# A change to a kernel

A Trainium2 kernel in raw Bass. Each change is traced through the code before it is run; then its result is given, and at the end why.

## The inputs

From the reference program:

~~~python
D_MODEL = 2048
BATCH = 1
SEQ = 256
DEPTH = 1
MIX_WIDTH = D_MODEL
GROUP_DIM = 128
CONV_WIDTH = MIX_WIDTH // 2
GM_WIDTH = MIX_WIDTH - CONV_WIDTH
CONV_GROUPS = CONV_WIDTH // GROUP_DIM
GM_HEADS = GM_WIDTH // GROUP_DIM
CONV_K = 3
CHUNK = 128
D_FF = 256 * math.ceil(8 * D_MODEL / 3 / 256)
N_MEM = 256
XA_HEADS = 4
XA_HEAD_DIM = D_MODEL // XA_HEADS
IN_COLS = 3 * CONV_WIDTH + 2 * GM_WIDTH
EPS = 1e-6
kernel_name = "hybrid_conv_gmlp_macaron_xattn"
_drawn_inputs = setup_inputs
def setup_inputs(seed: int = 0) -> dict:
    key = jax.random.key(seed)
    ks = jax.random.split(key, 32)
    f32 = jnp.float32
    def w(k, shape, fan_in):
        return jax.random.normal(k, shape, f32) * (fan_in ** -0.5)
    def gain(k, shape):
        return 1.0 + 0.1 * jax.random.normal(k, shape, f32)
    L = DEPTH
    return {
        "x": jax.random.normal(ks[0], (BATCH, SEQ, D_MODEL), f32),
        "mem": jax.random.normal(ks[1], (BATCH, N_MEM, D_MODEL), f32),
        "g_ffn1": gain(ks[2], (L, D_MODEL)),
        "w_ffn1_in": w(ks[3], (L, D_MODEL, 2 * D_FF), D_MODEL),
        "w_ffn1_out": w(ks[4], (L, D_FF, D_MODEL), D_FF),
        "g_mix": gain(ks[5], (L, D_MODEL)),
        "w_mix_in": w(ks[6], (L, D_MODEL, IN_COLS), D_MODEL),
        "conv_w": w(ks[7], (L, CONV_K, CONV_WIDTH), CONV_K),
        "conv_b": 0.01 * jax.random.normal(ks[8], (L, CONV_WIDTH), f32),
        "g_gm_v": gain(ks[9], (L, GM_WIDTH)),
        "w_spatial": w(ks[10], (L, GM_HEADS, CHUNK, CHUNK), CHUNK),
        "b_spatial": 1.0 + 0.1 * jax.random.normal(ks[11], (L, GM_HEADS, CHUNK), f32),
        "w_mix_out": w(ks[12], (L, MIX_WIDTH, D_MODEL), MIX_WIDTH),
        "g_xattn": gain(ks[13], (L, D_MODEL)),
        "g_mem": gain(ks[14], (L, D_MODEL)),
        "w_xq": w(ks[15], (L, D_MODEL, D_MODEL), D_MODEL),
        "w_xk": w(ks[16], (L, D_MODEL, D_MODEL), D_MODEL),
        "w_xv": w(ks[17], (L, D_MODEL, D_MODEL), D_MODEL),
        "w_xo": w(ks[18], (L, D_MODEL, D_MODEL), D_MODEL),
        "g_ffn2": gain(ks[19], (L, D_MODEL)),
        "w_ffn2_in": w(ks[20], (L, D_MODEL, 2 * D_FF), D_MODEL),
        "w_ffn2_out": w(ks[21], (L, D_FF, D_MODEL), D_FF),
        "g_final": gain(ks[22], (D_MODEL,)),
    }
def setup_inputs(seed=0):
    import zlib
    import numpy as np
    out = dict(_drawn_inputs(seed))
    spreads = {}
    factors = {'conv_b': 8.0, 'g_xattn': 8.0, 'g_mem': 5.592, 'g_ffn2': 7.575}
    for name, (base, spread) in spreads.items():
        noise = np.random.default_rng([zlib.crc32(name.encode()), seed]).standard_normal(out[name].shape)
        drawn = base * np.exp(spread * noise) if base else spread * noise
        out[name] = __import__('jax').numpy.asarray(drawn.astype(out[name].dtype))
    for name, factor in factors.items():
        out[name] = (out[name] * factor).astype(out[name].dtype)
    return out
~~~

## The kernel

This version passes the check below. Parts that the changes do not touch are left out, as marked.

~~~python
from contextlib import ExitStack
import concourse.bass as bass
from concourse import mybir
ALU = mybir.AluOpType
ACT = mybir.ActivationFunctionType
AX_X = mybir.AxisListType.X
F32 = mybir.dt.float32
F32R = mybir.dt.float32r
P = 128
TOK = 2
SEQ = TOK * P
Q = 32
BLK = 512
GW = 2 * BLK
SETW = 4 * BLK
RAW = 7
RING = 5
LATE = 13
EPS = 1e-6
XA_HEADS = 4
X_PARTS = ((0, 2), (2, 4), (4, 8), (8, 12), (12, 16))
def starts(steps):
    at, n = {}, 0
    for name, k in steps:
        at[name] = n
        n += k
    return at
def build(nc, x, mem, g_ffn1, w_ffn1_in, w_ffn1_out, g_mix, w_mix_in, conv_w, conv_b, g_gm_v, w_spatial, b_spatial,
          w_mix_out, g_xattn, g_mem, w_xq, w_xk, w_xv, w_xo, g_ffn2, w_ffn2_in, w_ffn2_out, g_final, out):
    D = x.shape[2]
    KD = D // P
    FF = w_ffn1_out.shape[1]
    KF = FF // P
    FG = FF // BLK
    HEADS = w_spatial.shape[1]
    HALF = GW // P
    HD = D // XA_HEADS
    DT = HD // P
    SCALE = float(HD) ** -0.5
# ... lines 40 to 45 left out
    UNITS = dict(groups)
    SET = {name: i % 2 for i, (name, _) in enumerate(groups)}
    def done(group):
        return UNIT0[group] + UNITS[group]
    pool_units = [*range(UNIT0["mix_out0"] + 1, done("mix_out1"), 2), *range(UNIT0["q0"] + 5, UNIT0["q0"] + 13, 2)]
    LOW = {}
# ... lines 52 to 55 left out
    TURN = starts([("x0", 4), ("x1", 4)] + f1 + [("ffn1_out0", 4), ("ffn1_out1", 4), ("H", 4), ("B", 4),
                  ("U", 4), ("mix_out0", 4), ("mix_out1", 4), ("q0", 4), ("q1", 4),
                  ("k0", 4), ("p0", 2), ("k1", 4), ("p1", 2), ("xo0", 4), ("xo1", 4)] + f2)
    HI = starts([("x0", 4), ("x1", 4)] + f1 + [("ffn1_out0", 4), ("ffn1_out1", 4), ("U", 4), ("mix_out0", 4),
                ("mix_out1", 4), ("q0", 4), ("q1", 4), ("k0", 4), ("p0", 2), ("k1", 4),
                ("p1", 2), ("pv0", 4), ("pv1", 4), ("xo0", 4), ("xo1", 4)] + f2)
    TAKEN = starts([("x0", 4), ("x1", 4)] + f1 + [("ffn1_out0", 4), ("ffn1_out1", 4), ("U", 4),
                   ("mix_out0", 4), ("mix_out1", 4), ("q0", 4), ("q1", 4), ("k0", 4),
                   ("p0", 2), ("k1", 4), ("p1", 2), ("pv0", 4), ("pv1", 4), ("xo0", 4), ("xo1", 4)] + f2)
    STAGED = starts([(f"ffn1_in{g}", 2) for g in range(FG)] + [(n, 2) for n in (
        "ffn1_out0", "ffn1_out1", "H", "B", "U", "mix_out0", "mix_out1", "q0", "q1", "k0", "k1", "xo0", "xo1")]
        + [(f"ffn2_in{g}", 2) for g in range(FG)] + [("ffn2_out0", 2), ("ffn2_out1", 2 * TOK)])
    SQUARED = starts([(n, 2) for n in ("x0", "x1", "ffn1_out0", "ffn1_out1", "mix_out0", "mix_out1", "mem0", "mem1",
                                       "xo0", "xo1", "ffn2_out0")] + [("ffn2_out1", 2 * TOK)])
    NORM = starts([(n, 1) for n in ("x", "ffn1", "v", "mix", "mem", "xo", "final0", "final1")])
    BASE = (nc.sbuf_base + 31) // 32 * 32
    KB = 1024
    PITCH = 256
    place = {"at": BASE}
    def lane(at, to):
        return at + (to - at) % PITCH
    def put(name, shape, dt, at=None):
        size = 4
        for s in shape[1:]:
            size *= s
        if at is None:
            at = place["at"]
            place["at"] = at + (size + 31) // 32 * 32
        return nc.alloc_sbuf_tensor_at(name, shape, dt, offset=at)
    h = put("h", [P, TOK, D], F32)
    LANE = place["at"] % PITCH
    xT_hi = put("xT_hi", [P, KD, SEQ], F32R)
    xT_lo = put("xT_lo", [P, KD, SEQ], F32R)
    loads = lane(place["at"], LANE)
    raw = put("raw", [P, RAW, GW], F32)
    w_lo = put("w_lo", [P, RAW, GW], F32R, at=loads)
    w_hi = put("w_hi", [P, RING, GW], F32R)
    stage = put("stage", [P, TOK, GW], F32)
    scratch = put("scratch", [P, GW], F32)
    ident = put("ident", [P, P], F32)
# ... lines 96 to 138 left out
    ROW = starts([(n, k) for n, _, k in vectors])
    NROWS = sum(k for _, _, k in vectors)
    def col(name, k):
        return cols[:, ROW[name] + k:ROW[name] + k + 1]
    with ExitStack() as ctx:
        def sem(name):
            return ctx.enter_context(nc.semaphore(name))
        ps = ctx.enter_context(nc.psum_tensor("ps", [P, 2 * SETW], F32))
        def bank(s, c0, n):
            return ps[:, s * SETW + c0:s * SETW + c0 + n]
        raw_loaded = [sem(f"raw_loaded{i}") for i in range(RAW)]
        hi_ready = sem("hi_ready")
        lo_ready = sem("lo_ready")
        lo_pool = sem("lo_pool")
        unit_used = sem("unit_used")
        staged = sem("staged")
        turned = sem("turned")
        hi_taken = sem("hi_taken")
        taken = sem("taken")
        silu_ready = sem("silu_ready")
        squared = sem("squared")
        ms_ready = sem("ms_ready")
        root_ready = sem("root_ready")
        rstd_ready = sem("rstd_ready")
        dve_step = sem("dve_step")
        act_step = sem("act_step")
        x_loaded = [sem(f"x_loaded{i}") for i in range(len(X_PARTS))]
        first_half = sem("first_half")
        gain_loaded = sem("gain_loaded")
        rows_loaded = sem("rows_loaded")
        gv_loaded = sem("gv_loaded")
        ws_loaded = sem("ws_loaded")
        mem_loaded = sem("mem_loaded")
        gfin_loaded = sem("gfin_loaded")
        ident_zero = sem("ident_zero")
        ident_ready = sem("ident_ready")
        ws_masked = sem("ws_masked")
        ws_turned = sem("ws_turned")
        mem_turned = sem("mem_turned")
        mem_hi = sem("mem_hi")
        mem_split = sem("mem_split")
        rows_turned = sem("rows_turned")
        cols_ready = sem("cols_ready")
        c_taken = sem("c_taken")
# ... lines 183 to 203 left out
        block = ctx.enter_context(nc.Block())
        def ffn_in_src(w, col0):
            v = w[0].rearrange("(k p) (s n) -> k p s n", p=P, s=2)
            return lambda k: v[k][:, :, bass.ds(col0, BLK)]
        def cols_src(w, col0):
            v = w[0].rearrange("(k p) n -> k p n", p=P)
            return lambda k: v[k][:, col0:col0 + GW]
        @block.sync
        def _(sp):
            def load_units(src, unit0, n, k0=0):
                for k in range(k0, n):
                    u = unit0 + k
                    dst = raw[:, u % RAW, :]
                    if len(src(k).shape) == 3:
                        dst = dst.rearrange("p (s n) -> p s n", s=2)
                    if u >= RAW:
                        sp.wait_ge(unit_used, u - RAW + 1)
                    sp.dma_start(dst, src(k)).then_inc(raw_loaded[u % RAW], 16)
            def load_ffn_in(f, w, k0=0):
                u0 = UNIT0[f"ffn{f}_in0"]
                load_units(ffn_in_src(w, 0), u0, KD, k0)
                for i in range(FG // 2):
                    for j in range(2):
                        load_units(ffn_in_src(w, i * GW + (1 + j) * BLK), i * (2 * KD) + (u0 + (1 + j) * KD), KD)
            def load_pair(name, w, n):
                for c in range(2):
                    load_units(cols_src(w, c * GW), UNIT0[f"{name}{c}"], n)
            xv = x[0].rearrange("(t p) n -> p t n", p=P)
            first = ffn_in_src(w_ffn1_in, 0)
            def load_x(i):
                part = slice(X_PARTS[i][0] * P, X_PARTS[i][1] * P)
                sp.dma_start(h[:, :, part], xv[:, :, part]).then_inc(x_loaded[i], 16)
            load_x(0)
            load_units(first, 0, 1)
            load_x(1)
            load_units(first, 0, 2, 1)
            load_x(2)
            load_units(first, 0, 4, 2)
            load_x(3)
            load_x(4)
            load_ffn_in(1, w_ffn1_in, 4)
            load_pair("ffn1_out", w_ffn1_out, KF)
            for name, c in (("C", 1), ("H", 2), ("B", 0), ("V", 4), ("U", 3)):
                load_units(cols_src(w_mix_in, c * GW), UNIT0[name], KD)
            sp.wait_ge(gated, 4)
            sp.dma_start(mem_nat[:, :, :], mem[0].rearrange("(t p) n -> p t n", p=P)).then_inc(mem_loaded, 16)
            load_pair("mix_out", w_mix_out, KD)
            load_pair("q", w_xq, KD)
            load_pair("k", w_xk, KD)
            load_pair("v", w_xv, KD)
            load_pair("xo", w_xo, KD)
            sp.wait_ge(pv_done, 8)
            sp.dma_start(g_fin[:, :], g_final.partition_broadcast(P)).then_inc(gfin_loaded, 16)
            load_ffn_in(2, w_ffn2_in)
            load_pair("ffn2_out", w_ffn2_out, KF)
            ov = out[0].rearrange("(t p) n -> p t n", p=P)
            for c in range(2):
                sp.wait_ge(out_ready[c], 1)
                sp.dma_start(ov[:, 0, c * GW:(c + 1) * GW], h[:, 0, c * GW:(c + 1) * GW]).then_inc(out_stored, 16)
            for c in (0, 1, 3, 2):
                sp.wait_ge(end_ready[c], 1)
                sp.dma_start(ov[:, 1, c * BLK:(c + 1) * BLK], h[:, 1, c * BLK:(c + 1) * BLK]).then_inc(out_stored, 16)
            sp.wait_ge(out_stored, 16 * 6)
        @block.gpsimd
        def _(pool):
            pool.memset(ident[:, :], 0.0).then_inc(ident_zero, 1)
            pool.wait_ge(ident_zero, 1)
            pool.affine_select(out=ident[:, :], in_=ident[:, :], compare_op=ALU.not_equal, fill=1.0, base=0,
                               pattern=[[-1, P]], channel_multiplier=1).then_inc(ident_ready, 1)
            pool.wait_ge(ws_loaded, 16)
            pool.affine_select(out=ws[:, :, :], in_=ws[:, :, :], compare_op=ALU.is_ge, fill=0.0, base=0,
                               pattern=[[0, HEADS], [-1, P]], channel_multiplier=1).then_inc(ws_masked, 1)
            for u in pool_units:
                pool.wait_ge(hi_ready, u + 1)
                nc.gpsimd.tensor_tensor(w_lo[:, u % RAW, :], raw[:, u % RAW, :], w_hi[:, u % RING, :].bitcast(F32),
                                        ALU.subtract).then_inc(lo_pool, 1)
        @block.scalar
        def _(act):
            def hi_units(unit0, k0, k1):
                for k in range(k0, k1):
                    u = unit0 + k
                    act.wait_ge(raw_loaded[u % RAW], 16 * (u // RAW + 1))
                    if u >= RING:
                        act.wait_ge(unit_used, u - RING + 1)
                    nc.scalar.activation(w_hi[:, u % RING, :], raw[:, u % RAW, :], ACT.Copy).then_inc(hi_ready, 1)
            def hi_scaled(dst, k0, g, s, name, b0=0, b1=4):
                for b in range(b0, b1):
                    act.wait_ge(turned, TURN[name] + b + 1)
                    for j in range(2):
                        k = 2 * b + j
                        ins = nc.scalar.activation(dst[:, k0 + k, :], bank(s, k * SEQ, SEQ), ACT.Copy, scale=col(g, k0 + k))
                    ins.then_inc(hi_taken, 1)
            def hi_mem(c, k0, k1):
                act.wait_ge(mem_turned, c + 1)
                for k in range(c * HALF + k0, c * HALF + k1):
                    nc.scalar.activation(memT_hi[:, k, :], memT_nat[:, k, :], ACT.Copy,
                                         scale=col("g_mem", k)).then_inc(mem_hi, 1)
            def hi_plain(dst, k0, s, banks, ready, first, b0=0):
                for b in range(banks):
                    act.wait_ge(ready, first + b + 1)
                    nc.scalar.activation(dst[:, bass.ds(k0 + 2 * b, 2), :].rearrange("p k t -> p (k t)"),
                                         bank(s, (b0 + b) * BLK, BLK), ACT.Copy).then_inc(hi_taken, 1)
            def squares(src, c, name):
                for t in range(TOK):
                    if SQUARED[name] + t > 0:
                        act.wait_ge(squared, SQUARED[name] + t)
                    nc.scalar.activation(scratch[:, :], src[:, t, c * GW:(c + 1) * GW], ACT.Square,
                                         accum_out=ssq[:, c, t:t + 1]).then_inc(squared, 1)
            def root(norm, n):
                act.wait_ge(ms_ready, NORM[norm] + 1)
                nc.scalar.activation(small[:, 1, 0:n], small[:, 0, 0:n], ACT.Sqrt).then_inc(root_ready, 1)
            def silu(s, used):
                act.wait_ge(unit_used, used)
                for t in range(TOK):
                    nc.scalar.activation(scratch[:, t * BLK:(t + 1) * BLK], bank(s, t * GW, BLK), ACT.Silu,
                                         scale=rstd[:, t:t + 1]).then_inc(silu_ready, 1)
            def resid(name, c, dst, g, first, half, at=8):
                hi_units(first, 0, 4)
                act.wait_ge(staged, STAGED[name] + TOK)
                squares(h, c, name)
                hi_units(first, 4, at)
                hi_scaled(dst, c * HALF, g, half, name)
            def resid_turned(name, c, dst, g, first, half):
                hi_units(first, 0, 4)
                act.wait_ge(staged, STAGED[name] + TOK)
                squares(h, c, name)
                hi_units(first, 4, 7)
                hi_scaled(dst, c * HALF, g, half, name, 0, 2)
                hi_units(first, 7, 12)
                hi_scaled(dst, c * HALF, g, half, name, 2, 4)
            def ffn_in(f, norm):
                u0 = UNIT0[f"ffn{f}_in0"]
                act.wait_ge(rstd_ready, NORM[norm] + 1)
                for i in range(FG // 2):
                    for j in range(2):
                        unit0 = i * (2 * KD) + (u0 + (1 + j) * KD)
                        hi_units(unit0, 0, 4)
                        silu(j, unit0)
                        hi_units(unit0, 4, 11)
                        hi_plain(hidT_hi, i * 8 + 4 * j, j, 2, turned, i * 4 + (TURN[f"ffn{f}_in0"] + 2 * j))
                        hi_units(unit0, 11, KD)
            def ffn_out(f):
                last = f"ffn{f}_in{FG - 1}"
                u0 = UNIT0[f"ffn{f}_out0"]
                hi_units(u0, 0, 4)
                silu(SET[last], u0)
                hi_units(u0, 4, 11)
                hi_plain(hidT_hi, 4 * (FG - 1), SET[last], 2, turned, TURN[last])
                hi_units(u0, 11, KF)
            def load_rows(name, v, k, landed):
                act.dma_start(rows[ROW[name]:ROW[name] + k, :], v.rearrange("(r c) -> r c", c=P)).then_inc(landed, 16)
            load_rows(*vectors[0], gain_loaded)
            act.wait_ge(ident_ready, 1)
            nc.scalar.activation(small[:, 3, 0:1], ident[:, 0:1], ACT.Copy)
            act.wait_ge(cols_ready, 1)
            hi_scaled(xT_hi, 0, "g_ffn1", 1, "x0", 0, 1)
            act.wait_ge(raw_loaded[0], 16)
            nc.scalar.activation(w_hi[:, 0, 0:BLK], raw[:, 0, 0:BLK], ACT.Copy).then_inc(first_half, 1)
            nc.scalar.activation(w_hi[:, 0, BLK:GW], raw[:, 0, BLK:GW], ACT.Copy).then_inc(hi_ready, 1)
            hi_units(0, 1, 2)
            hi_scaled(xT_hi, 0, "g_ffn1", 1, "x0", 1, 2)
            hi_units(0, 2, 3)
            hi_units(0, 3, 4)
            hi_scaled(xT_hi, 0, "g_ffn1", 1, "x0", 2, 4)
            hi_units(0, 4, 6)
            hi_scaled(xT_hi, HALF, "g_ffn1", 1, "x1", 0, 2)
            hi_units(0, 6, 8)
            hi_scaled(xT_hi, HALF, "g_ffn1", 1, "x1", 2, 4)
            hi_units(0, 8, 9)
            squares(h, 0, "x0")
            for k, (v0, v1) in ((9, (1, 3)), (10, (3, 5)), (11, (5, len(vectors)))):
                hi_units(0, k, k + 1)
                for v in vectors[v0:v1]:
                    load_rows(*v, rows_loaded)
            hi_units(0, 12, 13)
            squares(h, 1, "x1")
            root("x", TOK)
            hi_units(0, 13, KD)
            act.dma_start(ws[:, :, :], w_spatial[0].rearrange("h t s -> t h s")).then_inc(ws_loaded, 16)
            act.dma_start(g_v[:, :], g_gm_v[0].partition_broadcast(P)).then_inc(gv_loaded, 16)
            ffn_in(1, "x")
            ffn_out(1)
            u = UNIT0["ffn1_out1"]
            resid("ffn1_out0", 0, xT_hi, "g_mix", u, SET["ffn1_out0"], LATE)
            hi_units(u, LATE, KF)
            u = UNIT0["C"]
            resid_turned("ffn1_out1", 1, xT_hi, "g_mix", u, SET["ffn1_out1"])
            hi_units(u, 12, 14)
            root("ffn1", TOK)
            hi_units(u, 14, KD)
            u = UNIT0["H"]
            hi_units(u, 0, 4)
            act.wait_ge(unit_used, done("C"))
            act.wait_ge(rstd_ready, NORM["ffn1"] + 1)
            for t in range(TOK):
                nc.scalar.activation(c_buf[:, t, :], bank(SET["C"], t * GW, GW), ACT.Copy,
                                     scale=rstd[:, t:t + 1]).then_inc(c_taken, 1)
            hi_units(u, 4, KD)
            u = UNIT0["B"]
            hi_units(u, 0, LATE)
            for b in range(4):
                act.wait_ge(turned, TURN["H"] + b + 1)
                nc.scalar.activation(zT[:, 2 * b:2 * b + 2, :].rearrange("p k t -> p (k t)"), bank(SET["H"], b * BLK, BLK),
                                     ACT.Copy)
                for k in (2 * b, 2 * b + 1):
                    nc.scalar.activation(convT[:, k, :], bank(SET["H"], k * SEQ, SEQ), ACT.Identity,
                                         scale=col("conv_w", 2 * HALF + k), bias=col("conv_b", k)).then_inc(z_taken, 1)
            hi_units(u, LATE, KD)
            u = UNIT0["V"]
            hi_units(u, 0, LATE + 1)
            act.wait_ge(yc_product, 1)
            nc.scalar.activation(yT_hi[:, 0:HALF, :], convT[:, :, :], ACT.Copy).then_inc(yc_hi, 1)
            hi_units(u, LATE + 1, KD)
            u = UNIT0["U"]
            hi_units(u, 0, 4)
            act.wait_ge(unit_used, done("V"))
            for t in range(TOK):
                nc.scalar.activation(v_buf[:, t, :], bank(SET["V"], t * GW, GW), ACT.Copy,
                                     scale=rstd[:, t:t + 1]).then_inc(act_step, 1)
            act.wait_ge(act_step, TOK)
            act.wait_ge(staged, STAGED["H"] + TOK)
# ... lines 425 to 428 left out
            for hd in range(HEADS):
                if hd % 2 == 0:
                    act.wait_ge(gated, hd // 2 + 1)
                nc.scalar.activation(sg[:, :, hd * P:(hd + 1) * P],
                                     bank(SET["V"], hd * SEQ, SEQ).rearrange("p (t c) -> p t c", t=TOK), ACT.Identity,
                                     bias=col("b_spatial", hd)).then_inc(sg_ready, 1)
            hi_units(u, 14, KD)
            u = UNIT0["mix_out0"]
# ... lines 437 to 513 left out
            def end_square(n):
                act.wait_ge(staged, STAGED["ffn2_out1"] + n + 1)
                act.wait_ge(squared, SQUARED["ffn2_out1"] + n)
                nc.scalar.activation(scratch[:, 0:BLK], h[:, n // 2, GW + n % 2 * BLK:GW + (n % 2 + 1) * BLK], ACT.Square,
                                     accum_out=ssq_end[:, n // 2, n % 2:n % 2 + 1]).then_inc(squared, 1)
# ... lines 519 to 533 left out
        def _(dve):
            steps = [0]
            def chain(ins):
                ins.then_inc(dve_step, 1)
                steps[0] += 1
                dve.wait_ge(dve_step, steps[0])
            def lo_units(unit0, k0, k1):
                for k in range(k0, k1):
                    u = unit0 + k
                    if u in pool_units:
                        continue
                    dve.wait_ge(hi_ready, u + 1)
                    nc.vector.tensor_tensor(w_lo[:, u % RAW, :], raw[:, u % RAW, :], w_hi[:, u % RING, :].bitcast(F32),
                                            ALU.subtract).then_inc(lo_ready, 1)
            def lo_scaled(dst, hi, k0, g, s, name, b0=0, b1=4):
                for b in range(b0, b1):
                    dve.wait_ge(hi_taken, HI[name] + b + 1)
                    for j in range(2):
                        k = 2 * b + j
                        ins = nc.vector.scalar_tensor_tensor(out=dst[:, k0 + k, :], in0=bank(s, k * SEQ, SEQ),
                                                             scalar=col(g, k0 + k), in1=hi[:, k0 + k, :].bitcast(F32),
                                                             op0=ALU.mult, op1=ALU.subtract)
                    ins.then_inc(taken, 1)
            def lo_plain(dst, hi, k0, s, banks, first, b0=0):
                for b in range(banks):
                    dve.wait_ge(hi_taken, first + b + 1)
                    nc.vector.tensor_tensor(dst[:, bass.ds(k0 + 2 * b, 2), :].rearrange("p k t -> p (k t)"),
                                            bank(s, (b0 + b) * BLK, BLK),
                                            hi[:, bass.ds(k0 + 2 * b, 2), :].rearrange("p k t -> p (k t)").bitcast(F32),
                                            ALU.subtract).then_inc(taken, 1)
            def norm(name, total, count, res):
                ms, rt, inv, t = (small[:, i, 0:res.shape[1]] for i in range(4))
                if isinstance(total, tuple):
                    chain(nc.vector.tensor_tensor(t, total[0], total[1], ALU.add))
                    total = t
                nc.vector.tensor_scalar(ms, total, 1.0 / count, EPS, ALU.mult, ALU.add).then_inc(ms_ready, 1)
                dve.wait_ge(root_ready, NORM[name] + 1)
                chain(nc.vector.reciprocal(inv, rt))
                chain(nc.vector.tensor_tensor(t, inv, inv, ALU.mult))
                chain(nc.vector.tensor_tensor(t, t, ms, ALU.mult))
                chain(nc.vector.tensor_scalar(t, t, -0.5, 1.5, ALU.mult, ALU.add))
                nc.vector.tensor_tensor(res, inv, t, ALU.mult).then_inc(rstd_ready, 1)
                dve.wait_ge(rstd_ready, NORM[name] + 1)
            def add_resid(name, c, coef):
                dve.wait_ge(unit_used, done(name))
                for t in range(TOK):
                    hs = h[:, t, c * GW:(c + 1) * GW]
                    nc.vector.scalar_tensor_tensor(out=hs, in0=bank(SET[name], t * GW, GW), scalar=coef, in1=hs,
                                                   op0=ALU.mult, op1=ALU.add).then_inc(staged, 1)
            def resid(name, c, coef, g, first, by_dve=False):
                lo_units(first, 0, 4)
                add_resid(name, c, coef)
                if by_dve:
                    turn_between(name, h[:, :, c * GW:(c + 1) * GW], first)
                else:
                    lo_units(first, 4, 8)
                lo_scaled(xT_lo, xT_hi, c * HALF, g, SET[name], name)
            def turn_blocks(src, s, tiles, n0, n1, tile0=0):
                dst = bank(s, tile0 * SEQ, tiles * SEQ).rearrange("p (k t b) -> p t k b", t=TOK, b=P)
                src = src.rearrange("p t (k c) -> p t k c", c=P)
                for n in range(n0, n1):
                    q, j = n // 4, n % 4
                    ins = nc.vector.transpose(dst[j * Q:(j + 1) * Q, :, :, q * Q:(q + 1) * Q],
                                              src[q * Q:(q + 1) * Q, :, :, j * Q:(j + 1) * Q])
                    if n == 15:
                        ins.then_inc(turned, tiles // 2)
            def turn_sbuf(dst, src, landed, n0, n1):
                dst = dst.rearrange("p k (t b) -> p t k b", t=TOK)
                src = src.rearrange("p t (k c) -> p t k c", c=P)
                for n in range(n0, n1):
                    q, j = n // 4, n % 4
                    ins = nc.vector.transpose(dst[j * Q:(j + 1) * Q, :, :, q * Q:(q + 1) * Q],
                                              src[q * Q:(q + 1) * Q, :, :, j * Q:(j + 1) * Q])
                    if n == 15:
                        ins.then_inc(landed, 1)
            def turn_mem(c, u, k0, i0, i1):
                for i in range(i0, i1):
                    turn_sbuf(memT_nat[:, c * HALF:(c + 1) * HALF, :], mem_nat[:, :, c * GW:(c + 1) * GW], mem_turned,
                              2 * i, 2 * i + 2)
                    lo_units(u, k0 + i - i0, k0 + i - i0 + 1)
            def lo_mem(c, k0, k1):
                for k in range(c * HALF + k0, c * HALF + k1):
                    dve.wait_ge(mem_hi, k + 1)
                    nc.vector.scalar_tensor_tensor(out=memT_lo[:, k, :], in0=memT_nat[:, k, :], scalar=col("g_mem", k),
                                                   in1=memT_hi[:, k, :].bitcast(F32), op0=ALU.mult,
                                                   op1=ALU.subtract).then_inc(mem_split, 1)
# ... lines 620 to 638 left out
            def turn_between(name, src, u):
                lo_units(u, 4, 5)
                dve.wait_ge(staged, STAGED[name] + TOK)
                for i in range(8):
                    turn_blocks(src, SET[name], HALF, 2 * i, 2 * i + 2)
                    lo_units(u, 5 + i, 6 + i)
            def gate(s, silus):
                for t in range(TOK):
                    dve.wait_ge(silu_ready, silus + t + 1)
                    nc.vector.scalar_tensor_tensor(out=stage[:, t, 0:BLK], in0=bank(s, t * GW + BLK, BLK),
                                                   scalar=rstd[:, t:t + 1], in1=scratch[:, t * BLK:(t + 1) * BLK],
                                                   op0=ALU.mult, op1=ALU.mult).then_inc(staged, 1)
# ... lines 651 to 666 left out
            def ffn_out(f):
# ... lines 668 to 673 left out
                for q in range(4):
                    turn_blocks(stage[:, :, 0:BLK], SET[last], BLK // P, 4 * q, 4 * q + 4)
                    lo_units(u0, 5 + q, 6 + q)
                lo_units(u0, 9, 11)
                lo_plain(hidT_lo, hidT_hi, 4 * (FG - 1), SET[last], 2, HI[last])
                lo_units(u0, 11, KF)
            def scaled(name, scale):
                dve.wait_ge(unit_used, done(name))
                for t in range(TOK):
                    nc.vector.tensor_scalar(stage[:, t, :], bank(SET[name], t * GW, GW), scale[:, t:t + 1], None,
                                            ALU.mult).then_inc(staged, 1)
            halves = (ssq[:, 0, :], ssq[:, 1, :])
            dve.wait_ge(rows_turned, 1)
            nc.vector.tensor_copy(cols[:, 0:KD], bank(0, 0, KD)).then_inc(cols_ready, 1)
            dve.wait_ge(cols_ready, 1)
            lo_scaled(xT_lo, xT_hi, 0, "g_ffn1", 1, "x0", 0, 1)
            dve.wait_ge(first_half, 1)
            lo_units(0, 0, 2)
            lo_scaled(xT_lo, xT_hi, 0, "g_ffn1", 1, "x0", 1, 2)
            lo_units(0, 2, 4)
            lo_scaled(xT_lo, xT_hi, 0, "g_ffn1", 1, "x0", 2, 4)
            lo_units(0, 4, 6)
            lo_scaled(xT_lo, xT_hi, HALF, "g_ffn1", 1, "x1", 0, 2)
            lo_units(0, 6, 8)
            lo_scaled(xT_lo, xT_hi, HALF, "g_ffn1", 1, "x1", 2, 4)
            lo_units(0, 8, 12)
            lo_units(0, 12, 13)
            dve.wait_ge(squared, SQUARED["x1"] + 2)
            norm("x", halves, D, rstd[:, :])
            lo_units(0, 13, 14)
            lo_units(0, 14, KD)
            dve.wait_ge(rows_turned, 2)
            nc.vector.tensor_copy(cols[:, KD:NROWS], bank(1, KD, NROWS - KD)).then_inc(cols_ready, 1)
            dve.wait_ge(cols_ready, 2)
            ffn_in(1)
            ffn_out(1)
            u = UNIT0["ffn1_out1"]
            resid("ffn1_out0", 0, 0.5, "g_mix", u, by_dve=True)
            lo_units(u, LATE, KF)
            u = UNIT0["C"]
            resid_turned("ffn1_out1", 1, 0.5, "g_mix", u)
# ... lines 715 to 720 left out
            for n in range(16):
# ... lines 722 to 724 left out
                if n % 4 == 3:
                    lo_units(u, 4 + q, 5 + q)
            ins.then_inc(ws_turned, 1)
            lo_units(u, 8, KD)
            u = UNIT0["B"]
            lo_units(u, 0, 4)
            dve.wait_ge(unit_used, done("H"))
            for t in range(TOK):
                dve.wait_ge(c_taken, t + 1)
# ... lines 734 to 749 left out
            cv = convT[:, :, :].rearrange("p k t -> p (k t)")
            dve.wait_ge(turned, TURN["B"] + 4)
            nc.vector.tensor_tensor(cv, cv, bank(SET["B"], 0, SETW), ALU.mult).then_inc(yc_product, 1)
            lo_units(u, LATE, LATE + 2)
# ... lines 754 to 898 left out
            def end_add(n):
                hs = h[:, n // 2, GW + n % 2 * BLK:GW + (n % 2 + 1) * BLK]
                dve.wait_ge(last_block, n + 1)
                nc.vector.scalar_tensor_tensor(out=hs, in0=bank(SET["ffn2_out1"], n * BLK, BLK), scalar=0.5, in1=hs,
                                               op0=ALU.mult, op1=ALU.add).then_inc(staged, 1)
            def end_gain(n):
                dve.wait_ge(staged, STAGED["ffn2_out1"] + n + 1)
                nc.vector.tensor_tensor(stage[:, n // 2, n % 2 * BLK:(n % 2 + 1) * BLK],
                                        h[:, n // 2, GW + n % 2 * BLK:GW + (n % 2 + 1) * BLK],
                                        g_fin[:, GW + n % 2 * BLK:GW + (n % 2 + 1) * BLK], ALU.mult).then_inc(gained, 1)
            def end_part(t):
                dve.wait_ge(squared, SQUARED["ffn2_out1"] + 2 * t + 1)
                chain(nc.vector.scalar_tensor_tensor(out=ms_part[:, t:t + 1], in0=ssq_end[:, t, 0:1], scalar=1.0 / D,
                                                     in1=ms_part[:, t:t + 1], op0=ALU.mult, op1=ALU.add))
            ms, rt, inv, r = (small[:, i, 0:1] for i in range(4))
            def end_mean(t):
                dve.wait_ge(squared, SQUARED["ffn2_out1"] + 2 * t + 2)
                nc.vector.scalar_tensor_tensor(out=ms, in0=ssq_end[:, t, 1:2], scalar=1.0 / D, in1=ms_part[:, t:t + 1],
                                               op0=ALU.mult, op1=ALU.add).then_inc(ms_ready, 1)
            def end_rstd(t):
                dve.wait_ge(root_ready, NORM[f"final{t}"] + 1)
                chain(nc.vector.reciprocal(inv, rt))
                chain(nc.vector.scalar_tensor_tensor(out=r, in0=inv, scalar=ms, in1=inv, op0=ALU.mult, op1=ALU.mult))
                chain(nc.vector.tensor_scalar(r, r, -0.5, 1.5, ALU.mult, ALU.add))
                nc.vector.tensor_tensor(rstd[:, t:t + 1], inv, r, ALU.mult).then_inc(rstd_ready, 1)
                dve.wait_ge(rstd_ready, NORM[f"final{t}"] + 1)
# ... lines 925 to 943 left out
        def _(pe):
# ... lines 945 to 962 left out
            def turn(src, s, k1, k0=0):
                for k in range(k0, k1):
                    for t in range(TOK):
                        ins = nc.tensor.transpose(bank(s, k * SEQ + t * P, P), src(k, t), ident[:, :])
                    if k % 2 == 1:
                        ins.then_inc(turned, 1)
            def from_half(a, c):
                return lambda k, t: a[:, t, c * GW + k * P:c * GW + (k + 1) * P]
            def group(name, T_hi, T_lo, k0, k1, only=None):
                mul_units(UNIT0[name], UNITS[name], k0, k1, T_hi, T_lo, SET[name], only)
            def mul_split(out, lhs, rhs, first, last):
                for n, (a, b) in enumerate(((0, 0), (0, 1), (1, 0))):
                    ins = nc.tensor.matmul(out, lhs[a], rhs[b], start=first and n == 0, stop=last and n == 2)
                return ins
            def ffn_in(f):
                u0 = UNIT0[f"ffn{f}_in0"]
                for i in range(FG // 2):
                    for j in range(2):
                        unit0 = i * (2 * KD) + (u0 + (1 + j) * KD)
                        s = (1 + j) % 2
                        if j == 0:
                            pe.wait_ge(taken, i * 4 + TAKEN[f"ffn{f}_in0"])
                        else:
                            pe.wait_ge(taken, i * 4 + (TAKEN[f"ffn{f}_in0"] + 2))
                        mul_units(unit0, KD, 0, KD, xT_hi, xT_lo, s)
            def ffn_out(f):
                last = f"ffn{f}_in{FG - 1}"
                a, b = f"ffn{f}_out0", f"ffn{f}_out1"
                pe.wait_ge(taken, TAKEN[last])
                group(a, hidT_hi, hidT_lo, 0, KF - 4)
                pe.wait_ge(taken, TAKEN[last] + 2)
                group(a, hidT_hi, hidT_lo, KF - 4, KF)
                if f == 1:
# ... lines 996 to 1004 left out
            def warm(n):
                for _ in range(n):
                    nc.tensor.transpose(bank(0, BLK, P), ident[:, :], ident[:, :])
            def first_pass(k, xs, ws_, blocks):
                for b in blocks:
                    for t in range(TOK):
                        ins = nc.tensor.matmul(bank(0, t * GW + b * BLK, BLK), xs[:, k, t * P:(t + 1) * P],
                                               ws_[:, k % RING, b * BLK:(b + 1) * BLK],
                                               start=(k == 0 and xs is xT_hi and ws_ is w_hi), stop=False)
                return ins
            assert SET["ffn1_in0"] == 0
            pe.wait_ge(ident_ready, 1)
            warm(6)
            pe.wait_ge(gain_loaded, 16)
            nc.tensor.transpose(bank(0, 0, KD), rows[0:KD, :], ident[0:KD, 0:KD]).then_inc(rows_turned, 1)
            warm(4)
            pe.wait_ge(x_loaded[0], 16)
            turn(from_half(h, 0), 1, 2, 0)
            warm(8)
            pe.wait_ge(cols_ready, 1)
            pe.wait_ge(hi_taken, HI["x0"] + 1)
            for k in range(2):
                if k == 0:
                    pe.wait_ge(first_half, 1)
                    first_pass(k, xT_hi, w_hi, (0,))
                    pe.wait_ge(hi_ready, 1)
                    first_pass(k, xT_hi, w_hi, (1,))
                else:
                    pe.wait_ge(hi_ready, 2)
                    first_pass(k, xT_hi, w_hi, (0, 1))
                pe.wait_ge(taken, TAKEN["x0"] + 1)
                first_pass(k, xT_lo, w_hi, (0, 1))
                pe.wait_ge(x_loaded[k + 1], 16)
                turn(from_half(h, 0), 1, X_PARTS[k + 1][1], X_PARTS[k + 1][0])
                pe.wait_ge(lo_ready, k + 1)
                first_pass(k, xT_hi, w_lo, (0, 1)).then_inc(unit_used, 1)
            pe.wait_ge(taken, TAKEN["x0"] + 2)
            group("ffn1_in0", xT_hi, xT_lo, 2, 4)
            for q in range(2):
                pe.wait_ge(x_loaded[3 + q], 16)
                pe.wait_ge(taken, TAKEN["x0"] + 3 + q)
                turn(from_half(h, 1), 1, 4 * q + 4, 4 * q)
                group("ffn1_in0", xT_hi, xT_lo, 4 + 2 * q, 6 + 2 * q)
            for q in range(2):
                pe.wait_ge(taken, TAKEN["x1"] + 2 * q + 2)
                group("ffn1_in0", xT_hi, xT_lo, 8 + 2 * q, 10 + 2 * q)
            group("ffn1_in0", xT_hi, xT_lo, 12, 14)
            pe.wait_ge(rows_loaded, 16 * (len(vectors) - 1))
            nc.tensor.transpose(bank(1, 0, NROWS), rows[0:NROWS, :], ident[0:NROWS, 0:NROWS]).then_inc(rows_turned, 1)
            group("ffn1_in0", xT_hi, xT_lo, 14, KD)
            pe.wait_ge(cols_ready, 2)
            ffn_in(1)
            ffn_out(1)
            pe.wait_ge(taken, TAKEN["ffn1_out0"] + 4)
            group("C", xT_hi, xT_lo, 0, 8)
            pe.wait_ge(taken, TAKEN["ffn1_out1"] + 2)
            group("C", xT_hi, xT_lo, 8, 12)
            pe.wait_ge(taken, TAKEN["ffn1_out1"] + 4)
            group("C", xT_hi, xT_lo, 12, KD)
            group("H", xT_hi, xT_lo, 0, KD)
            pe.wait_ge(c_taken, TOK)
# ... lines 1066 to 1072 left out
            for hd in range(HEADS):
                ins = nc.tensor.matmul(bank(SET["V"], hd * SEQ, SEQ), wsT[:, hd, :], v_buf[:, :, hd * P:(hd + 1) * P],
                                       start=True, stop=True)
                if hd % 2 == 1:
                    ins.then_inc(gated, 1)
            group("U", xT_hi, xT_lo, 10, KD)
            pe.wait_ge(sg_ready, HEADS)
            pe.wait_ge(yc_ready, 1)
            group("mix_out0", yT_hi, yT_lo, 0, 4)
            group("mix_out0", yT_hi, yT_lo, 4, 8)
            pe.wait_ge(taken, TAKEN["U"] + 2)
            group("mix_out0", yT_hi, yT_lo, 8, 12)
            pe.wait_ge(taken, TAKEN["U"] + 4)
            group("mix_out0", yT_hi, yT_lo, 12, KD)
            pe.wait_ge(taken, TAKEN["U"] + 4)
            group("mix_out1", yT_hi, yT_lo, 0, KD)
            pe.wait_ge(taken, TAKEN["mix_out0"] + 4)
            group("q0", xT_hi, xT_lo, 0, 8)
            pe.wait_ge(taken, TAKEN["mix_out1"] + 2)
            group("q0", xT_hi, xT_lo, 8, 12)
            pe.wait_ge(taken, TAKEN["mix_out1"] + 4)
            group("q0", xT_hi, xT_lo, 12, KD)
            def scores(pair):
                pe.wait_ge(taken, TAKEN[f"k{pair}"] + 4)
                for j in range(4):
                    for d in range(DT):
                        k = pair * HALF + (j // 2) * DT + d
                        tok = slice((j % 2) * P, (j % 2 + 1) * P)
                        ins = mul_split(bank(SET[f"k{pair}"], j * SEQ, SEQ), (qT_hi[:, k, tok], qT_lo[:, k, tok]),
                                        (kT_hi[:, k, :], kT_lo[:, k, :]), d == 0, d == DT - 1)
                ins.then_inc(scored, 1)
            def turn_probs(pair):
                pe.wait_ge(probs_ready, pair + 1)
                for hd in range(2):
                    for m in range(2):
                        for t in range(TOK):
                            at = (hd * 2 + t) * SEQ + m * P
                            ins = nc.tensor.transpose(bank(SET[f"k{pair}"], GW + (hd * 2 + m) * SEQ + t * P, P),
                                                      scratch[:, at:at + P], ident[:, :])
                    ins.then_inc(turned, 1)
            def attend(pair):
                pe.wait_ge(v_split, TOK * (pair + 1))
                pe.wait_ge(taken, TAKEN[f"p{pair}"] + 2)
                for d in range(2 * DT):
                    for m in range(2):
                        dc = slice(d * P, (d + 1) * P)
                        tile = 4 * pair + 2 * (d // DT) + m
                        ins = mul_split(bank(SET[f"v{pair}"], d * SEQ, SEQ), (v_hi[:, m, dc], v_lo[:, m, dc]),
                                        (pT_hi[:, tile, :], pT_lo[:, tile, :]), m == 0, m == 1)
                    if d % 2 == 1:
                        ins.then_inc(pv_done, 1)
# ... lines 1124 to 1155 left out
_INS = ["x", "mem", "g_ffn1", "w_ffn1_in", "w_ffn1_out", "g_mix", "w_mix_in", "conv_w", "conv_b", "g_gm_v", "w_spatial",
        "b_spatial", "w_mix_out", "g_xattn", "g_mem", "w_xq", "w_xk", "w_xv", "w_xo", "g_ffn2", "w_ffn2_in",
        "w_ffn2_out", "g_final"]
def kernel(**inputs):
# ... lines 1160 to 1164 left out
    for name in _INS:
        a = np.ascontiguousarray(inputs[name])
        arrays[f"in_{name}"] = a
        args.append(nc.dram_tensor(f"in_{name}", a.shape, mybir.dt.from_np(a.dtype), kind="ExternalInput").ap())
    shape = arrays["in_x"].shape
    args.append(nc.dram_tensor("out_0", shape, F32, kind="ExternalOutput").ap())
# ... lines 1171 to 1174 left out
~~~

## The check

Each version is built for the chip and then run in the instruction-level simulator with its race detector on. The run must end, and the outputs must be finite and agree with the reference within bounds. A version can fail by a data race, a semaphore race, a deadlock, NaN or inf, wrong values, a read of memory that it has not written, or a refusal by the build. The simulator fills memory that was never written with NaN and refuses most reads of bytes that still belong to an earlier tile. The race detector takes semaphore waits and drains, with what follows from them, as order. Queue order serves between TensorE's matmuls and transposes, except in the row-tile case below; on another engine it does not order a compute instruction's write after an earlier compute instruction's read, whatever the distance. It also counts as data races, when nothing orders them, two engines on one PSUM bank and 32-partition quadrant, reads included; two matmuls from different row tiles of one tiling mode into one bank and quadrant; and two Pool instructions in which different Q7 cores both read or both write the same 16 partitions, the cores being counted from each operand's start partition. A wait on an engine's compute instruction covers its earlier compute instructions. Most reads of SBUF or PSUM bytes last written under another tensor's name are refused, padding included.

## Change 1, to the kernel above

~~~diff
--- before.py
+++ after.py
@@ -163,7 +163,10 @@
         dve_step = sem("dve_step")
         act_step = sem("act_step")
         x_loaded = [sem(f"x_loaded{i}") for i in range(len(X_PARTS))]
+        half_loaded = sem("half_loaded")
         first_half = sem("first_half")
+        tile_hi = sem("tile_hi")
+        tile_lo = sem("tile_lo")
         gain_loaded = sem("gain_loaded")
         rows_loaded = sem("rows_loaded")
         gv_loaded = sem("gv_loaded")
@@ -234,8 +237,7 @@
                 part = slice(X_PARTS[i][0] * P, X_PARTS[i][1] * P)
                 sp.dma_start(h[:, :, part], xv[:, :, part]).then_inc(x_loaded[i], 16)
             load_x(0)
-            load_units(first, 0, 1)
-            load_x(1)
+            sp.dma_start(raw[:, 0, BLK:GW], first(0)[:, 1, :]).then_inc(raw_loaded[0], 16)
             load_units(first, 0, 2, 1)
             load_x(2)
             load_units(first, 0, 4, 2)
@@ -353,13 +355,19 @@
             def load_rows(name, v, k, landed):
                 act.dma_start(rows[ROW[name]:ROW[name] + k, :], v.rearrange("(r c) -> r c", c=P)).then_inc(landed, 16)
             load_rows(*vectors[0], gain_loaded)
+            act.dma_start(raw[:, 0, 0:BLK], ffn_in_src(w_ffn1_in, 0)(0)[:, 0, :]).then_inc(half_loaded, 16)
+            part = slice(X_PARTS[1][0] * P, X_PARTS[1][1] * P)
+            act.dma_start(h[:, :, part], x[0].rearrange("(t p) n -> p t n", p=P)[:, :, part]).then_inc(x_loaded[1], 16)
             act.wait_ge(ident_ready, 1)
             nc.scalar.activation(small[:, 3, 0:1], ident[:, 0:1], ACT.Copy)
+            act.wait_ge(half_loaded, 16)
+            nc.scalar.activation(w_hi[:, 0, 0:BLK], raw[:, 0, 0:BLK], ACT.Copy).then_inc(first_half, 1)
             act.wait_ge(cols_ready, 1)
-            hi_scaled(xT_hi, 0, "g_ffn1", 1, "x0", 0, 1)
+            act.wait_ge(turned, TURN["x0"] + 1)
+            nc.scalar.activation(xT_hi[:, 0, :], bank(1, 0, SEQ), ACT.Copy, scale=col("g_ffn1", 0)).then_inc(tile_hi, 1)
             act.wait_ge(raw_loaded[0], 16)
-            nc.scalar.activation(w_hi[:, 0, 0:BLK], raw[:, 0, 0:BLK], ACT.Copy).then_inc(first_half, 1)
             nc.scalar.activation(w_hi[:, 0, BLK:GW], raw[:, 0, BLK:GW], ACT.Copy).then_inc(hi_ready, 1)
+            nc.scalar.activation(xT_hi[:, 1, :], bank(1, SEQ, SEQ), ACT.Copy, scale=col("g_ffn1", 1)).then_inc(hi_taken, 1)
             hi_units(0, 1, 2)
             hi_scaled(xT_hi, 0, "g_ffn1", 1, "x0", 1, 2)
             hi_units(0, 2, 3)
@@ -367,14 +375,13 @@
             hi_scaled(xT_hi, 0, "g_ffn1", 1, "x0", 2, 4)
             hi_units(0, 4, 6)
             hi_scaled(xT_hi, HALF, "g_ffn1", 1, "x1", 0, 2)
-            hi_units(0, 6, 8)
-            hi_scaled(xT_hi, HALF, "g_ffn1", 1, "x1", 2, 4)
-            hi_units(0, 8, 9)
+            hi_units(0, 6, 9)
             squares(h, 0, "x0")
             for k, (v0, v1) in ((9, (1, 3)), (10, (3, 5)), (11, (5, len(vectors)))):
                 hi_units(0, k, k + 1)
                 for v in vectors[v0:v1]:
                     load_rows(*v, rows_loaded)
+            hi_scaled(xT_hi, HALF, "g_ffn1", 1, "x1", 2, 4)
             hi_units(0, 12, 13)
             squares(h, 1, "x1")
             root("x", TOK)
@@ -686,17 +693,30 @@
             dve.wait_ge(rows_turned, 1)
             nc.vector.tensor_copy(cols[:, 0:KD], bank(0, 0, KD)).then_inc(cols_ready, 1)
             dve.wait_ge(cols_ready, 1)
-            lo_scaled(xT_lo, xT_hi, 0, "g_ffn1", 1, "x0", 0, 1)
+            dve.wait_ge(tile_hi, 1)
+            nc.vector.scalar_tensor_tensor(out=xT_lo[:, 0, :], in0=bank(1, 0, SEQ), scalar=col("g_ffn1", 0),
+                                           in1=xT_hi[:, 0, :].bitcast(F32), op0=ALU.mult,
+                                           op1=ALU.subtract).then_inc(tile_lo, 1)
             dve.wait_ge(first_half, 1)
-            lo_units(0, 0, 2)
+            lo_units(0, 0, 1)
+            dve.wait_ge(hi_taken, HI["x0"] + 1)
+            nc.vector.scalar_tensor_tensor(out=xT_lo[:, 1, :], in0=bank(1, SEQ, SEQ), scalar=col("g_ffn1", 1),
+                                           in1=xT_hi[:, 1, :].bitcast(F32), op0=ALU.mult,
+                                           op1=ALU.subtract).then_inc(taken, 1)
+            lo_units(0, 1, 2)
             lo_scaled(xT_lo, xT_hi, 0, "g_ffn1", 1, "x0", 1, 2)
             lo_units(0, 2, 4)
             lo_scaled(xT_lo, xT_hi, 0, "g_ffn1", 1, "x0", 2, 4)
             lo_units(0, 4, 6)
             lo_scaled(xT_lo, xT_hi, HALF, "g_ffn1", 1, "x1", 0, 2)
-            lo_units(0, 6, 8)
+            lo_units(0, 6, 7)
+            dve.wait_ge(x_loaded[4], 16)
+            dve.wait_ge(turned, TURN["x1"] + 2)
+            for q in range(4):
+                turn_blocks(h[:, :, 12 * P:D], 1, 4, 4 * q, 4 * q + 4, 4)
+                lo_units(0, 7 + q, 8 + q)
+            lo_units(0, 11, 12)
             lo_scaled(xT_lo, xT_hi, HALF, "g_ffn1", 1, "x1", 2, 4)
-            lo_units(0, 8, 12)
             lo_units(0, 12, 13)
             dve.wait_ge(squared, SQUARED["x1"] + 2)
             norm("x", halves, D, rstd[:, :])
@@ -1021,33 +1041,39 @@
             pe.wait_ge(x_loaded[0], 16)
             turn(from_half(h, 0), 1, 2, 0)
             warm(8)
-            pe.wait_ge(cols_ready, 1)
+            pe.wait_ge(first_half, 1)
+            pe.wait_ge(tile_hi, 1)
+            first_pass(0, xT_hi, w_hi, (0,))
+            pe.wait_ge(tile_lo, 1)
+            first_pass(0, xT_lo, w_hi, (0,))
+            pe.wait_ge(hi_ready, 1)
+            first_pass(0, xT_hi, w_hi, (1,))
+            first_pass(0, xT_lo, w_hi, (1,))
+            pe.wait_ge(lo_ready, 1)
+            first_pass(0, xT_hi, w_lo, (0, 1)).then_inc(unit_used, 1)
             pe.wait_ge(hi_taken, HI["x0"] + 1)
-            for k in range(2):
-                if k == 0:
-                    pe.wait_ge(first_half, 1)
-                    first_pass(k, xT_hi, w_hi, (0,))
-                    pe.wait_ge(hi_ready, 1)
-                    first_pass(k, xT_hi, w_hi, (1,))
-                else:
-                    pe.wait_ge(hi_ready, 2)
-                    first_pass(k, xT_hi, w_hi, (0, 1))
-                pe.wait_ge(taken, TAKEN["x0"] + 1)
-                first_pass(k, xT_lo, w_hi, (0, 1))
-                pe.wait_ge(x_loaded[k + 1], 16)
-                turn(from_half(h, 0), 1, X_PARTS[k + 1][1], X_PARTS[k + 1][0])
-                pe.wait_ge(lo_ready, k + 1)
-                first_pass(k, xT_hi, w_lo, (0, 1)).then_inc(unit_used, 1)
+            pe.wait_ge(hi_ready, 2)
+            first_pass(1, xT_hi, w_hi, (0, 1))
+            pe.wait_ge(taken, TAKEN["x0"] + 1)
+            first_pass(1, xT_lo, w_hi, (0, 1))
+            pe.wait_ge(x_loaded[1], 16)
+            turn(from_half(h, 0), 1, X_PARTS[1][1], X_PARTS[1][0])
+            pe.wait_ge(lo_ready, 2)
+            first_pass(1, xT_hi, w_lo, (0, 1)).then_inc(unit_used, 1)
             pe.wait_ge(taken, TAKEN["x0"] + 2)
-            group("ffn1_in0", xT_hi, xT_lo, 2, 4)
-            for q in range(2):
-                pe.wait_ge(x_loaded[3 + q], 16)
-                pe.wait_ge(taken, TAKEN["x0"] + 3 + q)
-                turn(from_half(h, 1), 1, 4 * q + 4, 4 * q)
-                group("ffn1_in0", xT_hi, xT_lo, 4 + 2 * q, 6 + 2 * q)
-            for q in range(2):
-                pe.wait_ge(taken, TAKEN["x1"] + 2 * q + 2)
-                group("ffn1_in0", xT_hi, xT_lo, 8 + 2 * q, 10 + 2 * q)
+            group("ffn1_in0", xT_hi, xT_lo, 2, 3)
+            pe.wait_ge(x_loaded[2], 16)
+            turn(from_half(h, 0), 1, X_PARTS[2][1], X_PARTS[2][0])
+            group("ffn1_in0", xT_hi, xT_lo, 3, 4)
+            pe.wait_ge(taken, TAKEN["x0"] + 3)
+            group("ffn1_in0", xT_hi, xT_lo, 4, 5)
+            pe.wait_ge(x_loaded[3], 16)
+            pe.wait_ge(taken, TAKEN["x0"] + 4)
+            turn(from_half(h, 1), 1, 4, 0)
+            group("ffn1_in0", xT_hi, xT_lo, 5, 8)
+            pe.wait_ge(taken, TAKEN["x1"] + 2)
+            group("ffn1_in0", xT_hi, xT_lo, 8, 12)
+            pe.wait_ge(taken, TAKEN["x1"] + 4)
             group("ffn1_in0", xT_hi, xT_lo, 12, 14)
             pe.wait_ge(rows_loaded, 16 * (len(vectors) - 1))
             nc.tensor.transpose(bank(1, 0, NROWS), rows[0:NROWS, :], ident[0:NROWS, 0:NROWS]).then_inc(rows_turned, 1)
~~~

### Trace

1. The hunks, in order.
- New semaphores `half_loaded`, `tile_hi`, `tile_lo`.
- SP: unit 0 loads only `raw[:, 0, BLK:GW]` on `raw_loaded[0]`; `load_x(1)` leaves SP.
- ACT start: new DMAs into `raw[:, 0, 0:BLK]` (`half_loaded`) and x part 1 (`x_loaded[1]`). The copies of x tiles 0 and 1 out of PSUM are split: tile 0 signals `tile_hi`, tile 1 signals `hi_taken`.
- ACT: `hi_scaled(... "x1", 2, 4)` moves behind `hi_units(0, 11, 12)`.
- DVE: the low parts of tiles 0 and 1 are split (`tile_lo`, `taken`). x tiles 12 to 15 are now transposed by `turn_blocks` into `bank(1, 4*SEQ, 4*SEQ)`.
- PE: `pe.wait_ge(cols_ready, 1)` is removed, the k = 0 and k = 1 passes are unrolled, the turns move later, and the PE turn of x tiles 12 to 15 is gone.

2. PSUM map. `SETW = 2048` fp32 columns and one bank holds 512. Set 0 is banks 0 to 3, set 1 is banks 4 to 7. `bank(1, 0, SEQ)` is columns 2048 to 2303. `bank(1, SEQ, SEQ)` is columns 2304 to 2559. Bank 4 spans columns 2048 to 2559, so tile 0 and tile 1 share bank 4, each on all 128 partitions. Before the change, ACT read both tiles, incremented `hi_taken` on the second, and `lo_scaled` waited for that count before touching the bank.

3. Accesses to bank 4 after the PE turn, which signals `turned` = 1.
- A1, ACT: `activation(xT_hi[:, 0, :], bank(1, 0, SEQ), ...)`, increments `tile_hi`.
- A2, ACT: copy of `raw[:, 0, BLK:GW]` after `raw_loaded[0]` >= 16, SBUF only, increments `hi_ready`.
- A3, ACT: `activation(xT_hi[:, 1, :], bank(1, SEQ, SEQ), ...)`, increments `hi_taken`.
- D1, DVE: `scalar_tensor_tensor(out=xT_lo[:, 0, :], in0=bank(1, 0, SEQ), ...)` after `dve.wait_ge(tile_hi, 1)`, increments `tile_lo`.
- D2, DVE: reads `bank(1, SEQ, SEQ)` after `dve.wait_ge(hi_taken, HI["x0"] + 1)`.

A1 precedes D1 through `tile_hi`. A3 precedes D2 through `hi_taken` >= 1.

4. Is D1 ordered against A3? ACT's waits up to A3 are `ident_ready`, `half_loaded`, `cols_ready` >= 1, `turned` >= 1 and `raw_loaded[0]` >= 16. `cols_ready` = 1 comes from the DVE `tensor_copy`, which is earlier than D1. `turned` = 1 comes from PE before any wait on `tile_lo`. `raw_loaded[0]` comes from an SP DMA issued with no wait on DVE. So D1 is not ordered before A3.

In the other direction, DVE's waits up to D1 are `rows_turned`, `cols_ready` and `tile_hi` >= 1, which covers A1 and earlier ACT instructions only. The only wait on `tile_lo` is `pe.wait_ge(tile_lo, 1)`. So A3 is not ordered before D1.

The columns differ, but the check counts two engines on one bank and quadrant as a race, reads included. The Trainium skill, "PSUM — Partial Sum Buffer", states that a ScalarE read and a VectorE read collide on one bank and quadrant even at disjoint columns. D1 and A3 are an unordered pair on bank 4, all four quadrants.

5. The removed `pe.wait_ge(cols_ready, 1)`. It kept `first_pass` from writing bank 0 while DVE read `bank(0, 0, KD)`. PE now waits on `tile_hi` >= 1, and A1 stands behind `act.wait_ge(cols_ready, 1)`. That chain orders the first matmul after the copy. The `warm(8)` transposes write `bank(0, BLK, P)`, bank 1, and so miss the copy's bank.

6. The split load of unit 0. `first(0)` has shape [128, 2, 512]; index `[:, 0, :]` fills columns 0 to 511 and `[:, 1, :]` fills 512 to 1023. `raw_loaded[0]` still receives one 16 for unit 0, so unit 7 waits for 16 × 2 = 32 as the formula gives. `lo_units(0, 0, 1)` reads all of `raw[:, 0, :]` after `hi_ready` >= 1, which comes from A2; A2 follows the waits on `half_loaded` and `raw_loaded[0]`, and the wait on A2 covers the first-half copy. Both halves are written before that read. The PE turn of part 1 stands behind `pe.wait_ge(x_loaded[1], 16)`.

7. Accumulation flags. `start` is true for k = 0 with `xT_hi` and `w_hi`. Block 0 writes banks 0 and 2 (t = 0, 1), block 1 writes banks 1 and 3. The order is start on 0 and 2, add on 0 and 2, start on 1 and 3, add on 1 and 3, then `w_lo` on all four. Each bank gets its start first and only once, so no partial sum is cleared.

8. Counts. `turned`: part 0 gives 1, part 1 gives 2, part 2 (k = 5, 7) gives 4, `turn(from_half(h, 1), 1, 4, 0)` gives 6. `turn_blocks` increments by `tiles // 2` = 2 at n = 15, reached at q = 3, giving 8 = `TURN["x1"] + 4`. Can the DVE increment meet a wait meant for PE? It stands behind `dve.wait_ge(turned, TURN["x1"] + 2)`, value 6, so it comes last. `hi_taken` and `taken` each still get 1 for bank 4, and 8 in all for x0 and x1.

9. The DVE transposes into banks 6 and 7. `tile0 * SEQ` = 1024 gives columns 3072 to 4095. Input is SBUF fp32, output PSUM fp32, in 32 × 32 blocks; a 4-byte PSUM write is legal for VectorE. `h[:, :, 1536:2048]` is x part 4, read after `x_loaded[4]` >= 16. The earlier ACT reads of banks 6 and 7 (x0, b = 2, 3) are covered by DVE's wait on `hi_taken` >= 6. The earlier DVE reads signal `taken` 3 and 4; PE waits for `taken` >= 4 before the turn that brings `turned` to 6, and DVE waits for 6. That chain orders the writes after DVE's own reads. ACT reads the banks at `turned` >= 7 and >= 8, both met by the one increment.

10. Deadlock test on the moved `hi_scaled`. ACT runs `hi_units` up to unit 11, which needs `unit_used` >= 11 − 5 + 1 = 7. PE runs units 5 to 7 after the turn; they need low parts 5 to 7, and `lo_units(0, 7, 8)` needs `hi_ready` >= 8, which needs `unit_used` >= 3. DVE reaches n = 15 after the low part of unit 9, needing `hi_ready` >= 10 and so `unit_used` >= 5. None of these depends on x1 banks 2 and 3, so no cycle forms in the printed lines. The waits inside `mul_units` are left out.

11. PE writes to set 1. The turn into bank 5 and the turn into banks 6 and 7 are first uses by x tiles. The turn back into banks 4 and 5 follows `taken` >= 4, which covers D1, D2 and the reads of bank 5.

12. Weighing. Steps 5 to 11 close on named waits. Step 4 leaves D1 and A3 on bank 4 with no semaphore chain in either direction, on every schedule, within the first instructions of the run. No new operand in the printed lines looks illegal for the build. The forecast is a data race, a PSUM bank conflict between ScalarE and VectorE reads.

Verdict before the run: it fails with a data race (chance of passing: 4 in 100).

### Result

The version failed with a data race.

~~~text
PsumBankConflict: PSUM bank conflict (core 0): DVE READ(ps) and the earlier Activation READ(ps) both use PSUM bank 4, partitions 0-31, and nothing orders them: the earlier instruction is Activation instruction #8 and engine DVE is only synchronized with Activation instructions through #6.
Prior Instruction I-1709 : ACT Activation out=[dt.float32r@xT_hi_50_set+256:[[4096, 128], [1, 256]]] in=[dt.float32@ps_set+2304:[[4096, 128], [1, 256]], 0, dt.float32@cols_59_set+1:[[128, 128], [1, 1]], 0] func=ActivationFunctionType.Copy  update:S[hi_taken]++1
Current Instruction I-4498 : DVE TensorScalarPtr wait:S[tile_hi]>=1 out=[dt.float32r@xT_lo_51_set:[[4096, 128], [1, 256]]] in=[dt.float32@ps_set+2048:[[4096, 128], [1, 256]], dt.float32@cols_59_set:[[128, 128], [1, 1]], dt.float32@xT_hi_50_set:[[4096, 128], [1, 256]]] op0=AluOpType.mult reverse0=False op1=AluOpType.subtract reverse1=False apply_transpose=False is_tensor_scalar_addr=False is_scalar_tensor_tensor=True is_tensor_tensor_scan=False negate_second_output=False  update:S[tile_lo]++1
~~~

## Trying a fix

Step 4 found this fault: its A3 is I-1709, reading columns from 2304 before `hi_taken`; its D1 is I-4498, reading from 2048 after `tile_hi` >= 1. Both use bank 4. ACT must wait on `tile_lo` before A3; delaying D1 until A3 would undo the split.

~~~diff
--- before.py
+++ after.py
@@ -368,4 +368,5 @@
             act.wait_ge(raw_loaded[0], 16)
             nc.scalar.activation(w_hi[:, 0, BLK:GW], raw[:, 0, BLK:GW], ACT.Copy).then_inc(hi_ready, 1)
+            act.wait_ge(tile_lo, 1)
             nc.scalar.activation(xT_hi[:, 1, :], bank(1, SEQ, SEQ), ACT.Copy, scale=col("g_ffn1", 1)).then_inc(hi_taken, 1)
             hi_units(0, 1, 2)
~~~

D1 increments `tile_lo`, so the new wait orders its bank 4 read before A3, while A1 and D2 keep their own waits. D1 needs only `tile_hi`, which ACT signals before the wait, so no cycle forms. No count changes. The remaining risk is a second fault hidden by the first, mainly in the moved turns, the DVE writes to banks 6 and 7, or the unprinted `mul_units`; the printed chains there appear complete. Chance of passing: 88 in 100.

The patched version passed the check.

The run confirms that `act.wait_ge(tile_lo, 1)` removes the race and that no deadlock or second fault followed in the simulator; the patched version was not run on a chip. It cures the fault and gives up the overlap of D1 with A3. "ACT must wait" is too strong: a separate bank for tile 1 would also do. "would undo the split" overstates: PE could still start its first high pass on `tile_hi`.

## Why change 1 failed

The rule that decides is that two engines must not use one PSUM bank and quadrant unordered, reads at disjoint columns included. It stands in the check and in the Trainium skill, "PSUM — Partial Sum Buffer". That page reports an error status and wrong read data on trn2, so a run on the chip would be expected to go wrong where the two reads overlap in time (not run).

The trace in hindsight. Step 4 decided it, with the bank map of step 2 and the access list of step 3. Step 10 rested on the left-out waits of `mul_units`. The patched version keeps all the lines examined in steps 5 to 11 and adds only one wait on ACT, which changes no semaphore count, so its run settles the deadlock doubt and the semaphore counts for the simulator. The trace named no second fault, and the run showed none.

To carry over. When one signal that covered all reads of a PSUM bank is split into finer signals, compute the bank of each piece (column // 512 for fp32) and check that any two accesses to the same bank and quadrant by different engines among TensorE, ScalarE and VectorE are still ordered, directly or through a chain of waits, reads at disjoint columns included.
